# A change to a kernel

A Trainium2 kernel in raw Bass. Each change is traced through the code before it is run; then its result is given, and at the end why.

## The inputs

From the reference program:

~~~python
D_MODEL = 1024
BATCH = 1
SEQ = 1024
DEPTH = 1
DEC_BATCH = 8
DEC_SEQ = 4
PAST_LEN = 4096
PAGE_SIZE = 128
POOL_WINDOWS = (2, 4, 8, 16)
N_POOL_GROUPS = len(POOL_WINDOWS)
POOL_WIDTH = D_MODEL // 2
POOL_GROUP = POOL_WIDTH // N_POOL_GROUPS
POOL_HIST = max(POOL_WINDOWS) - 1
ATTN_GROUPS = ((128, 1), (512, 4), (2048, 16))
N_ATTN_GROUPS = len(ATTN_GROUPS)
HEAD_DIM = 64
HEADS_PER_GROUP = D_MODEL // 256
GROUP_WIDTH = HEADS_PER_GROUP * HEAD_DIM
ROPE_THETA = 10000.0
QB = 128
D_FF = 11 * D_MODEL // 4
CONV_W = 3
RMS_EPS = 1e-6
GATE_OFF = POOL_WIDTH + 3 * N_ATTN_GROUPS * GROUP_WIDTH
IN_WIDTH = GATE_OFF + 2 * D_MODEL
kernel_name = 'hybrid_pool_dilated_attn_convffn_step'
_drawn_inputs = setup_inputs
def setup_inputs(seed: int = 0) -> dict:
    key = jax.random.key(seed)
    ks = iter(jax.random.split(key, 32))
    def nrm(shape, scale):
        return scale * jax.random.normal(next(ks), shape, jnp.float32)
    wb = [min(w, PAST_LEN) for w, _ in ATTN_GROUPS]
    kvs = (DEPTH, DEC_BATCH)
    hd = (HEADS_PER_GROUP, HEAD_DIM)
    return {
        'x_prompt': nrm((BATCH, SEQ, D_MODEL), 1.0),
        'x_sample': nrm((DEC_BATCH, DEC_SEQ, D_MODEL), 1.0),
        'state_pool': nrm((DEPTH, DEC_BATCH, POOL_HIST, POOL_WIDTH), 1.0),
        'cache_k_w128': nrm(kvs + (wb[0],) + hd, 1.0),
        'cache_v_w128': nrm(kvs + (wb[0],) + hd, 1.0),
        'cache_k_w512': nrm(kvs + (wb[1],) + hd, 1.0),
        'cache_v_w512': nrm(kvs + (wb[1],) + hd, 1.0),
        'cache_k_w2048': nrm(kvs + (wb[2],) + hd, 1.0),
        'cache_v_w2048': nrm(kvs + (wb[2],) + hd, 1.0),
        'state_ffn_conv': nrm((DEPTH, DEC_BATCH, CONV_W - 1, 2 * D_FF), 1.0),
        'norm_mix_pre': 1.0 + nrm((DEPTH, D_MODEL), 0.05),
        'norm_mix_post': 1.0 + nrm((DEPTH, D_MODEL), 0.05),
        'norm_ffn_pre': 1.0 + nrm((DEPTH, D_MODEL), 0.05),
        'norm_ffn_post': 1.0 + nrm((DEPTH, D_MODEL), 0.05),
        'w_in': nrm((DEPTH, D_MODEL, IN_WIDTH), D_MODEL ** -0.5),
        'b_gate': nrm((DEPTH, 2 * D_MODEL), 0.1),
        'pool_w': nrm((DEPTH, N_POOL_GROUPS, POOL_GROUP, POOL_GROUP), POOL_GROUP ** -0.5),
        'pool_scale': 1.0 + nrm((DEPTH, POOL_WIDTH), 0.1),
        'w_branch_pool': nrm((DEPTH, POOL_WIDTH, D_MODEL), POOL_WIDTH ** -0.5),
        'w_branch_attn': nrm((DEPTH, GROUP_WIDTH, D_MODEL), GROUP_WIDTH ** -0.5),
        'w_out': nrm((DEPTH, D_MODEL, D_MODEL), D_MODEL ** -0.5),
        'ffn_w_up': nrm((DEPTH, D_MODEL, 2 * D_FF), D_MODEL ** -0.5),
        'ffn_conv_w': nrm((DEPTH, CONV_W, 2 * D_FF), CONV_W ** -0.5),
        'ffn_conv_b': nrm((DEPTH, 2 * D_FF), 0.02),
        'ffn_w_down': nrm((DEPTH, D_FF, D_MODEL), D_FF ** -0.5),
    }
def setup_inputs(seed=0):
    import zlib
    import numpy as np
    out = dict(_drawn_inputs(seed))
    spreads = {}
    factors = {'ffn_conv_b': 3.542}
    for name, (base, spread) in spreads.items():
        noise = np.random.default_rng([zlib.crc32(name.encode()), seed]).standard_normal(out[name].shape)
        drawn = base * np.exp(spread * noise) if base else spread * noise
        out[name] = __import__('jax').numpy.asarray(drawn.astype(out[name].dtype))
    for name, factor in factors.items():
        out[name] = (out[name] * factor).astype(out[name].dtype)
    return out
~~~

## The kernel

This version passes the check below. Parts that the changes do not touch are left out, as marked.

~~~python
from contextlib import ExitStack
import numpy as np
import concourse.bass as bass
from concourse import mybir
F32 = mybir.dt.float32
F32R = mybir.dt.float32r
ALU = mybir.AluOpType
ACT = mybir.ActivationFunctionType
AX_X = mybir.AxisListType.X
P = 128
D = 1024
KC = D // P
# ... lines 13 to 15 left out
T = TP + TS
# ... lines 17 to 19 left out
WINDOWS = ((128, 1), (512, 4), (2048, 16))
# ... lines 21 to 35 left out
HALF, BH, HK = T // 2, T // 4, KC // 2
# ... lines 37 to 69 left out
def build(nc, io):
    ctx = ExitStack()
    with ctx:
# ... lines 73 to 150 left out
        Z = sb.end()
# ... lines 152 to 232 left out
        h2_hi, h2_f = at(Z)("h2_hi", [P, KC, T], F32R), at(Z)("h2_f", [P, KC, T])
# ... lines 234 to 240 left out
        t_lo = {1: h2_hi[:, 0:HK, HALF:T], 2: h2_lo[:, 0:HK, HALF:T], 3: h1_lo[:, 0:HK, :], 4: h1_lo[:, HK:KC, :]}
        RIGHT = {1: (h2_hi[:, 0:HK, 0:HALF], h2_lo[:, 0:HK, 0:HALF]), 2: (h2_hi[:, HK:KC, 0:HALF], h2_lo[:, HK:KC, 0:HALF]),
                 3: (h2_hi[:, HK:KC, HALF:T], h2_lo[:, HK:KC, HALF:T]), 4: (t_hi[4], t_lo[4]), 5: (t_hi[1], t_lo[1]),
# ... lines 244 to 270 left out
        RING = TW + 2 * 4 * KC * P
        wr_hi = [at(RING + 4 * KC * P * i)(f"wr_hi{i}", [P, HK, P], F32R) for i in range(4)]
# ... lines 273 to 289 left out
        PS = ctx.enter_context(nc.psum_tensor("PS", [P, 8, 512], F32))
# ... lines 291 to 304 left out
        caches = [(io[f"cache_k_w{w}"][0].rearrange("b w h d -> b w (h d)"),
                   io[f"cache_v_w{w}"][0].rearrange("b w h d -> b w (h d)")) for w, _ in WINDOWS]
        outs = {(n, g, s): io[f"{n}{WINDOWS[g][0]}_{s}"][0].rearrange("b w h d -> b w (h d)")
# ... lines 308 to 368 left out
        a_turned = sem("a_turned")
        a_qkT = sem("a_qkT")
# ... lines 371 to 470 left out
        def _(sp):
# ... lines 472 to 510 left out
            def cached(which, g, b):
                _, dil = WINDOWS[g]
# ... lines 513 to 653 left out
            with sp.Fori(0, NB) as b:
                for a, name in ((0, "k"), (1, "v")):
                    load_up(b * 2 + (a + 1))
                    load_history(b * 2 + (a + 1))
                    for g, (w, _) in enumerate(WINDOWS):
# ... lines 659 to 715 left out
        def _(pool):
# ... lines 717 to 774 left out
            for g, (w, _) in enumerate(WINDOWS):
# ... lines 776 to 839 left out
        def _(pe):
# ... lines 841 to 916 left out
            def turn_probs(g, u):
# ... lines 918 to 921 left out
                for h in range(NH):
                    for _, blk in blocks_of(g, u):
# ... lines 924 to 927 left out
            def weigh_values(g, u):
# ... lines 929 to 935 left out
                for h in range(NH):
                    for _, blk in blocks:
# ... lines 938 to 1058 left out
                pe.transpose(PS[:, 6, NG * P:NG * P + DH], oT[:, :], ident[0:DH, 0:DH]).then_inc(s_turned, 1)
            def turn_sample():
                pe.wait_ge(s_rows_in, 16 * (NG * NH + 2 * NT * NH + 1))
                pe.wait_ge(c_lo, 4 + 1)
                for c in range(2):
                    last = pe.transpose(PS[:, 7, c * TS:(c + 1) * TS], sat[:, c * P:(c + 1) * P], ident[0:TS, 0:TS])
                last.then_inc(c_turned, 1)
            def branch(j, bank):
                if j == 0:
                    pe.wait_ge(ba_split, 2)
                    pe.wait_ge(c_lo, 5 + 1)
                    pe.wait_ge(sga_done, 1)
                elif j < KC - 1:
                    pe.wait_ge(ba_used, j)
                else:
                    pe.wait_ge(sga_done, KC)
                for k in range(2):
                    for n, (w, x) in enumerate(((ba_hi, attnT_hi), (ba_hi, attnT_lo), (ba_lo, attnT_hi))):
                        for b in range(NBLK):
                            last = pe.matmul(PS[:, bank + b, 0:BW], w[:, k, j * P:(j + 1) * P], x[:, k, b * BW:(b + 1) * BW],
                                             start=(k == 0 and n == 0), stop=(k == 1 and n == 2))
                last.then_inc(ba_done, 1)
            pe.wait_ge(merge_done, KC + 1)
            pe.wait_ge(p_nat, 1)
            channels(PAIR_GA, 0, KC, hT_hi, hT_lo, sig_done, KC + 1,
                     {1: turn_heads, 3: lambda: turn_attn(0), 6: lambda: turn_attn(1)})
            channels(PAIR_GA, 1, KC, hT_hi, hT_lo, merge_done, KC + 1,
                     {1: lambda: turn_attn(2), 4: lambda: turn_attn(3), 7: turn_sample})
            branch(0, 0)
            for j in range(2, KC):
                channels(PAIR_GA + j // 2, j % 2, KC, hT_hi, hT_lo, sga_done, j, first=3)
                branch(j - 1, 0)
            branch(KC - 1, 3)
            def out_tile(i):
                t0, rows = tile_of(ORDER[i])
                if i:
                    pe.wait_ge(mg_done, i + 2)
                pe.wait_ge(o_x2, i + 1)
                for k in range(KC):
                    if i == 0:
                        pe.wait_ge(wo_lo_done, k + 1)
                        pe.wait_ge(mg_done, 1 if k < KC - 2 else 2)
                    if i == 0 and k == 0:
                        pe.wait_ge(ba_used, KC - 1)
                    hi, lo = (mg_hi[i % 2] if i else mg_first)[:, k, 0:rows], mg_lo[:, k, t0:t0 + rows]
                    for j, (x, w) in enumerate(((hi, wo_hi), (hi, wo_lo), (lo, wo_hi))):
                        for b in range(2):
                            last = pe.matmul(PS[0:rows, 2 * (i % 2) + b, :], x, w[:, k, b * 512:(b + 1) * 512],
                                             start=(k == 0 and j == 0), stop=(k == KC - 1 and j == 2))
                last.then_inc(o_mm, 1)
            def turn_out(i):
                rows, bank = tile_of(ORDER[i])[1], 6 if i == 8 else 4 + 2 * (i % 2)
                pe.wait_ge(hn_ready[1], i + 1)
                pe.wait_ge(ht_done[1], i + 2 if i == 8 else i + 1)
                for c in range(KC):
                    last = pe.transpose(PS[:, bank + c // 4, (c % 4) * P:(c % 4) * P + rows],
                                        row[0:rows, c * P:(c + 1) * P], ident[0:rows, 0:rows])
                last.then_inc(ht_turned[1], 1)
            for i in range(NTILE):
                out_tile(i)
                if i:
                    turn_out(i - 1)
            def turn_tails(f):
                pe.wait_ge(ctail_done, f * 2 + 2)
                pe.wait_ge(cnat_done, f)
                for a in range(2):
                    last = pe.transpose(PS[0:2 + 2 * NB, 7, a * P:(a + 1) * P], ctail[a][:, :], ident[:, :])
                last.then_inc(ctail_t, 1)
            def turn_history(f):
                pe.wait_ge(chist_in, f * 16 + 16)
                pe.wait_ge(cedge, f)
                for a in range(2):
                    last = pe.transpose(PS[:, 6, a * P:(a + 1) * P], chist[:, a, :], ident[:, :])
                last.then_inc(chist_t, 1)
            def product(n, q, slot, bank, blocks=(0, 1)):
                hi, lo = RIGHT[n]
                pe.wait_ge(w_lo, q + (U0 + 1))
                for k in range(HK):
                    for j, (w, x) in enumerate(((wr_hi, hi), (wr_hi, lo), (wr_lo, hi))):
                        for b in blocks:
# ... lines 1139 to 1144 stand in the diff
                    pe.wait_ge(c_out, f * 7 + (U0 - 4))
                product(1, q, slot[0], 2).then_inc(p_done, 1)
                if first:
                    pe.wait_ge(o_step, 2 * NTILE)
                else:
# ... lines 1150 to 1161 stand in the diff
                    pe.wait_ge(t_lo_done, U0 + 3)
                    product(7, q + 3, slot[3], 2, (1,)).then_inc(p_done, 1)
                    pe.wait_ge(t_sums, TS0 + 8)
                else:
                    product(6, q + 2, slot[2], 4).then_inc(p_done, 1)
                    turn_history(f)
                    pe.wait_ge(u_out, f + (U0 + 1))
                    product(7, q + 3, slot[3], 2).then_inc(p_done, 1)
                pe.wait_ge(c_out, f * 7 + (U0 + 1))
                product(4, q + 4, slot[4], 0).then_inc(p_done, 1)
                if first:
                    pe.wait_ge(t_lo_done, U0 + 5)
                else:
                    turn_tails(f - 1)
                pe.wait_ge(c_out, f * 7 + (U0 + 2))
                product(5, q + 5, slot[5], 4).then_inc(p_done, 1)
                pe.wait_ge(c_out, f * 7 + (U0 + 4))
                product(3, q + 6, slot[6], 0).then_inc(p_done, 1)
            pe.wait_ge(ht_done[1], 7 + 2)
            up(0, 0, True)
            with pe.Fori(0, (FC - 2) // 4) as i:
                for r in range(1, 5):
                    up(i * 4 + r, r % 4)
            up(FC - 1, (FC - 1) % 4)
            pe.wait_ge(c_out, 7 * FC - 1 + U0)
            for G in range(3):
                tiles = [(3 * G + x, (3 * G + x) % 4, x * P) for x in range(3)]
                def part(f, n, pair, t0):
                    slot, rows = (G * FC + f) % NWD, tile_of(n)[1]
                    if n == 8:
                        passes = ((2 * TS, wd_hi), (TS, wd_lo))
                        for j, (both, w) in enumerate(passes if f < FC - 1 else passes[::-1]):
                            for b in range(2):
                                mm = pe.matmul(PS[0:both, 2 * pair + b, :], as_hi[slot][:, t0:t0 + both], w[slot][:, b * 512:(b + 1) * 512],
                                               start=(f == 0 and j == 0), stop=(f == FC - 1 and j == 1))
                        return mm
                    for j, (x, w) in enumerate(((as_hi, wd_hi), (as_hi, wd_lo), (as_lo, wd_hi))):
                        for b in range(2):
                            mm = pe.matmul(PS[0:rows, 2 * pair + b, :], x[slot][:, t0:t0 + rows], w[slot][:, b * 512:(b + 1) * 512],
                                           start=(f == 0 and j == 0), stop=(f == FC - 1 and j == 2))
                    return mm
                for f in range(FC - LATE):
                    pe.wait_ge(wd_lo_done, G * FC + f + 1)
                    for n, pair, t0 in [tiles[1], tiles[2], tiles[0]] if G == 0 else tiles:
                        if f == 0 and n == 0:
                            pe.wait_ge(c_out, 7 * FC + U0)
                        if f == 0 and n == 3:
                            pe.wait_ge(cnat_done, FC)
                        if f == 0 and n >= 4:
                            pe.wait_ge(f_free, n - 3)
                        mm = part(f, n, pair, t0)
                    mm.then_inc(wd_used, 1)
                    if G == 0 and f == 2:
                        turn_tails(FC - 1)
                late = [tiles[DOWN_ORDER[3 * G + x] - 3 * G] for x in range(3)]
                for x, (n, pair, t0) in enumerate(late):
                    for f in range(FC - LATE, FC):
                        pe.wait_ge(wd_lo_done, G * FC + f + 1)
                        mm = part(f, n, pair, t0)
                        if x == 2:
                            mm.then_inc(wd_used, 1)
                        elif f == FC - 1:
                            mm.then_inc(f_mm, 1)
        @block.scalar
        def _(act):
            def credit(s, n):
                act.nop().then_inc(s, n)
            credit(ss_done, 1)
            credit(sig_done, 1)
            def split_turned(u, n):
                t0, c0 = (TP, OWN) if n == 8 else (n * P, 0)
                bank = 2 + 2 * u + 2 * (n % 2)
                act.wait_ge(ht_turned[u], n + 1 + 2)
                act.activation(hT_hi[:, :, t0:t0 + P - c0],
                               PS[:, bank:bank + 2, :].rearrange("p b (c t) -> p (b c) t", t=P)[:, :, c0:P],
                               ACT.Copy).then_inc(ht_hi[u], 1)
                if n == 8:
                    for h in range(2):
                        act.activation(smp[h][:, :, 0:TS], PS[:, bank + h, :].rearrange("p (c t) -> p c t", t=P)[:, :, c0:P],
                                       ACT.Copy).then_inc(ht_hi[u], 1)
# ... lines 1242 to 1458 left out
            def out_turned(i):
# ... lines 1460 to 1464 left out
                if front:
                    act.activation(h1[:, :, t0:t0 + front], both[:, :, 0:front], ACT.Copy)
                    act.activation(h2_hi[:, 0:HK, t0:t0 + front], both[:, 0:HK, 0:front], ACT.Copy)
                act.activation(h2_hi[:, HK:KC, t0:t0 + rows], both[:, HK:KC, 0:rows], ACT.Copy).then_inc(ht_hi[1], 1)
            def split_weights(q, slot, src):
                if not isinstance(q, int) or q >= 4:
                    act.wait_ge(p_done, q + (U0 - 3))
                act.activation(wr_hi[slot][:, :, :], src, ACT.Copy).then_inc(w_hi, 1)
# ... lines 1473 to 1599 left out
        def _(dve):
# ... lines 1601 to 1947 left out
            def out_turned(i):
# ... lines 1949 to 1955 left out
                if front == rows:
                    dve.tensor_tensor(h2_lo[:, :, t0:t0 + rows], both[:, :, 0:rows], h2_hi[:, :, t0:t0 + rows].bitcast(F32),
# ... lines 1958 to 1960 left out
                dve.tensor_tensor(h2_lo[:, HK:KC, t0:t0 + rows], both[:, HK:KC, 0:rows], h2_hi[:, HK:KC, t0:t0 + rows].bitcast(F32), ALU.subtract)
                if front:
                    dve.tensor_tensor(h2_lo[:, 0:HK, t0:t0 + front], both[:, 0:HK, 0:front], h2_hi[:, 0:HK, t0:t0 + front].bitcast(F32),
# ... lines 1964 to 1969 left out
            def low_weights(q, slot, src):
                dve.wait_ge(w_hi, q + (U0 + 1))
                dve.tensor_tensor(wr_lo[slot][:, :, :], src, wr_hi[slot][:, :, :].bitcast(F32), ALU.subtract).then_inc(w_lo, 1)
# ... lines 1973 to 2151 left out
for _w, _ in WINDOWS:
# ... lines 2153 to 2155 left out
def kernel(**inputs):
# ... lines 2157 to 2165 left out
    return tuple(r.results[0][f"out_{name}"] for name, _ in _OUT)
~~~

## The check

Each version is built for the chip and then run in the instruction-level simulator with its race detector on. The run must end, and the outputs must be finite and agree with the reference within bounds. A version can fail by a data race, a semaphore race, a deadlock, NaN or inf, wrong values, a read of memory that it has not written, or a refusal by the build. The simulator fills memory that was never written with NaN and refuses most reads of bytes that still belong to an earlier tile.

## Change 1, to the kernel above

~~~diff
--- before.py
+++ after.py
@@ -1139,6 +1139,9 @@
                             last = pe.matmul(PS[:, bank + b, 0:BH], w[slot][:, k, :], x[:, k, b * BH:(b + 1) * BH],
                                              start=(k == 0 and j == 0), stop=(k == HK - 1 and j == 2))
                 return last
+            def keep_running(n):
+                for _ in range(n):
+                    pe.matmul(PS[:, 5, :], wr_hi[0][:, 0, :], h2_hi[:, 0, 0:512], start=True, stop=True)
             def up(f, r, first=False):
                 q, slot = f * 7, [(7 * r + i) % 4 for i in range(7)]
                 if not first:
@@ -1150,12 +1153,16 @@
                     pe.wait_ge(c_out, f * 7 + U0)
                 product(2, q + 1, slot[1], 0).then_inc(p_done, 1)
                 if first:
+                    keep_running(5)
                     turn_out(8)
+                    keep_running(8)
                     pe.wait_ge(t_sums, TS0 + 4)
                     product(6, q + 2, slot[2], 4, (0,))
+                    keep_running(10)
                     pe.wait_ge(u_out, U0 + 1)
                     pe.wait_ge(t_lo_done, U0 + 1)
                     product(7, q + 3, slot[3], 2, (0,))
+                    keep_running(2)
                     pe.wait_ge(t_lo_done, U0 + 2)
                     product(6, q + 2, slot[2], 4, (1,)).then_inc(p_done, 1)
                     turn_history(f)
~~~

### Trace

1. The diff, hunk by hunk.
- New `keep_running(n)`: n matmuls on PE into `PS[:, 5, :]` (bank 5, 128 partitions, 512 columns). They read `wr_hi[0][:, 0, :]` and `h2_hi[:, 0, 0:512]` and touch no semaphore.
- `keep_running(5)` goes between `product(2, ...)` and `turn_out(8)`.
- `keep_running(8)` goes before the `t_sums` wait.
- `keep_running(10)` goes after half 0 of product 6.
- `keep_running(2)` goes after half 0 of product 7. All four calls are under `if first:`, so they run once, in `up(0, 0, True)`, 25 matmuls in all.

2. Operands. The stationary operand is [128, 128] F32R and the moving operand [128, 512] F32R. The output is 512 fp32, or 2048 bytes, which is exactly one bank. The width 512 fits inside T. Both names are F32R tensors that products already use as operands. Shapes and legality close.

3. Does bank 5 hold something live at the first call? The banks nearby are:
- product 1: 2 and 3
- product 2: 0 and 1
- `turn_out(8)`: 6 and 7
- product 6: 4 with block 0, 5 with block 1

The last printed user of bank 5 before `up` is `turn_out(6)`, with bank 4 + 2*(6%2) = 4, covering 4 and 5. For i below 8 `turn_out(i)` reuses the pair of tile i-2 after `ht_done[1] >= i+1`, so by the same count the threshold that frees tile 6 is 9. `pe.wait_ge(ht_done[1], 7 + 2)` is 9 and stands before `up(0, 0, True)`. Tile 7 may still be being read, but it sits in banks 6 and 7. Bank 5 is free.

4. Can the filler spoil product 6? Block 0 accumulates in bank 4 and ends with stop at k=3, j=2. The fillers of 10 and 2 clear written bits in bank 5 only. Block 1 then begins with `start=True` in bank 5 and overwrites. The Trainium skill's PSUM page says that `first_mm` clears one bank's bits over the written quadrants, and that PE writes land in issue order. Product 6's `p_done` comes only after block 1, so no reader is released onto filler data. The values close.

5. Who writes `h2_hi[:, 0, 0:512]`? Product 1 reads `h2_hi[:, 0:HK, 0:HALF]`, with HALF = T // 2 >= 512, so those columns are ready before it. `t_lo[1]` aliases `h2_hi[:, 0:HK, HALF:T]`, which starts to the right of column 512. RIGHT[1] is needed again by every later `up`, so the left half stays. No clash is printed here.

6. Who writes `wr_hi[0]`? For f=0, r=0 the slots are 0, 1, 2, 3, 0, 1, 2. Weights q=0 and q=4 share slot 0. `product(1, q, slot[0], 2).then_inc(p_done, 1)` ends the only intended use of q=0. ACT refills with `act.wait_ge(p_done, q + (U0 - 3))` and then writes all of `wr_hi[slot]`. For q=4 the threshold is U0+1, for q=5 U0+2, for q=6 U0+3. With w_lo's q=0 wait at U0+1, the base is U0 and product 1 brings `p_done` to U0+1.

7. Does anything hold q=4's refill until the fillers are done? They run with `p_done` at U0+2, after product 2. Product 6's increment, U0+3, comes only after all 25. The refill's own wait is therefore satisfied before the first filler, and the fillers increment nothing. PE has finished product 1, but the filler's read of `wr_hi[0]` is later than the event that releases the slot.

8. Could ACT's program order still protect it? Some ACT work may wait for `turn_out(8)`, which would cover the first 5 but not the later 8, 10 and 2. Only an ACT wait fed by something after the last filler, such as `p_done` at U0+3, would cover all. The ACT order around q=4 lies in left-out lines 1473 to 1599. The printed guard orders slot 0 against product 1 alone.

9. A middle and a last trip: r=1 to 4 and FC-1 call `up` with first False, so no filler runs and slot reuse is unchanged. No wait count changes, since the fillers add no increments and no waits. Deadlock and semaphore races close.

10. Weighing. Bank 5, `h2_hi` and the accumulation groups hold. The open place is ACT's write of q=4 weights into `wr_hi[0]` against PE's filler reads of it, released at U0+1 while the reads come after U0+2. The filler product is discarded, so values would stay right, but the race detector should report the unordered SBUF access. A data race is the forecast, with the unseen ACT order as the remaining doubt.

Verdict before the run: it fails with a data race (chance of passing: 30 in 100).

### Result

The version failed with a data race.

~~~text
RaceCondition: Single-core race (core 0)
WRITE(wr_hi0_234) without proper synchronization with prior op READ(wr_hi0_234) which is PE instruction #4654, but this WRITE is only synchronized with PE instructions through #4624.
Prior Instruction I-6290 :  PE Matmult out=[dt.float32@PS_set+2560:[[4096, 128], [1, 512]]] in=[dt.float32r@h2_hi_190_set:[[8448, 128], [1, 512]], dt.float32r@wr_hi0_234_set:[[512, 128], [1, 128]]] start_tensor_calc=True stop_tensor_calc=True tile_size=(128, 128) tile_position=(0, 0) 
Current Instruction I-9563 : ACT Activation wait:S[a_turned]>=25 out=[dt.float32r@wr_hi0_234_set:[[512, 128], [1, 512]]] in=[dt.float32@tw_stage1_69_set+512:[[1024, 128], [1, 512]], 0, 1, 0] func=ActivationFunctionType.Copy  update:S[a_qkT]++1
~~~

## Trying a fix

Steps 6 and 7 found it. The READ is `keep_running` on `wr_hi[0]`, PE #4654; the WRITE is ACT's I-9563, which is synchronized with PE only through #4624. The repair must supply a stationary operand nobody refills: `h2_hi[:, 0, 0:P]`, inside the moving operand's range.

~~~diff
--- before.py
+++ after.py
@@ -1142,5 +1142,5 @@
             def keep_running(n):
                 for _ in range(n):
-                    pe.matmul(PS[:, 5, :], wr_hi[0][:, 0, :], h2_hi[:, 0, 0:512], start=True, stop=True)
+                    pe.matmul(PS[:, 5, :], h2_hi[:, 0, 0:P], h2_hi[:, 0, 0:512], start=True, stop=True)
             def up(f, r, first=False):
                 q, slot = f * 7, [(7 * r + i) % 4 for i in range(7)]
~~~

All 25 fillers stop reading the weight ring, so the refill at `p_done` needs no further order. The new operand is F32R, 128 by 128, and product 1 has already read those columns. No count, wait or byte of space changes, and bank 5 is overwritten by block 1 of product 6. What remains is an unseen write to the left half of `h2_hi`, or a reader of bank 5 that the first race hid; both look unlikely. Chance of passing: 88 in 100.

The patched version passed the check.

The run confirms the patched version as a whole; it was not run on a chip. The patch cures the fault for the check: all four filler calls stay where they were, with no order added and no overlap given up. A new operand was not the only repair that the rule allows, whatever "must" says above: an order that holds the refill until the last filler has read would also meet it (not tried). The forecast's "bank 5 is overwritten by block 1 of product 6" holds for the 264 columns which that block uses, not for all 512. That nothing refills the left half of `h2_hi` rested partly on left-out lines.

## Why change 1 failed

The deciding rule comes from the message and the code: an overwrite must be ordered after every earlier read of the same bytes, even a read whose result is thrown away. Before the change, the `p_done` increment at the end of product 1 followed PE's last use of q=0's weights, so the printed refill wait was enough.

A chip's results would not be harmed (not run). The racing access is only a read, and its product goes to bank 5, where product 6 block 1 later overwrites, with `start=True`, the BH = T // 4 = 264 columns that it uses. By the Trainium skill's PSUM page, `first_mm` overwrites and PE writes land in issue order.

On a chip. Only the checker objects to this; by the code and the pages no harm to the result on a chip follows (not run).

The trace in hindsight. The forecast was right. Step 7 decided it, and it holds. Recounted: 5+8+10+2 = 25 fillers; slots 0, 1, 2, 3, 0, 1, 2; the row of 8448 elements in the message gives T = 8448/8 = 1056 and HALF = 528, so step 5's claim of at least 512 holds. Step 8 left open, on left-out ACT lines, whether ACT's own order covers the fillers; the message settles that it does not cover #4654. The patched version keeps the bank 5 writes and the moving read of `h2_hi`, so in the simulator steps 3 to 5 stand.

To carry over. When filler matmuls are added to keep PE busy, check each operand's buffer for the event that lets another engine refill it, and whether the filler is issued after that event with no other wait that holds the refill back until the filler has read; a discarded result does not excuse the read from the race check.
